# A change to a kernel

A Trainium2 kernel in raw Bass. Each change is traced through the code before it is run; then its result is given, and at the end why.

## The inputs

From the reference program:

~~~python
D_MODEL = 1024
BATCH = 1
SEQ = 256
DEPTH = 2
N_A_LAYERS = (DEPTH + 1) // 2
N_B_LAYERS = DEPTH // 2
N_DENSE = (DEPTH + 1) // 2
N_MOE = DEPTH // 2
MLA_HEADS = 8
QK_NOPE = 128
QK_ROPE = 64
V_HEAD = 128
Q_LORA = 384
KV_LORA = 256
ROPE_THETA = 10000.0
Q_BLOCK = 128
SWA_HEADS = 16
SWA_KV_HEADS = 2
SWA_HEAD_DIM = 64
WINDOW = 128
BLOCK = 128
REL_BUCKETS = 32
REL_MAX_DIST = 128
D_FF = 2816
N_EXPERTS = 8
TOP_K = 2
D_FF_EXPERT = 3584
EPS = 1e-6
NEG_INF = -1e30
kernel_name = "yoco_mla_swa_sink_t5_moe_trunk"
_drawn_inputs = setup_inputs
def setup_inputs(seed: int = 0) -> dict:
    key = jax.random.key(seed)
    ks = iter(jax.random.split(key, 40))
    f32 = jnp.float32
    def w(shape, fan_in):
        return jax.random.normal(next(ks), shape, f32) * (fan_in ** -0.5)
    def gain(shape):
        return 1.0 + 0.1 * jax.random.normal(next(ks), shape, f32)
    def small(shape, s=0.02):
        return s * jax.random.normal(next(ks), shape, f32)
    x = jax.random.normal(next(ks), (BATCH, SEQ, D_MODEL), f32)
    offset = jax.random.randint(next(ks), (BATCH, 1), 0, 1024, dtype=jnp.int32)
    positions = (offset + jnp.arange(SEQ, dtype=jnp.int32)[None, :]).astype(jnp.int32)
    kvw = SWA_KV_HEADS * SWA_HEAD_DIM
    return {
        "x": x,
        "positions": positions,
        "mla_w_in": w((N_A_LAYERS, D_MODEL, Q_LORA + KV_LORA + QK_ROPE), D_MODEL),
        "mla_g_q": gain((N_A_LAYERS, Q_LORA)),
        "mla_g_kv": gain((N_A_LAYERS, KV_LORA)),
        "mla_w_uq": w((N_A_LAYERS, Q_LORA, MLA_HEADS * (QK_NOPE + QK_ROPE)), Q_LORA),
        "mla_w_ukv": w((N_A_LAYERS, KV_LORA, MLA_HEADS * (QK_NOPE + V_HEAD)), KV_LORA),
        "mla_w_o": w((N_A_LAYERS, MLA_HEADS * V_HEAD, D_MODEL), MLA_HEADS * V_HEAD),
        "kv_g": gain((D_MODEL,)),
        "kv_w": w((D_MODEL, 2 * kvw), D_MODEL),
        "kv_b": small((2 * kvw,)),
        "swa_w_q": w((N_B_LAYERS, D_MODEL, SWA_HEADS * SWA_HEAD_DIM), D_MODEL),
        "swa_b_q": small((N_B_LAYERS, SWA_HEADS * SWA_HEAD_DIM)),
        "swa_sinks": small((N_B_LAYERS, SWA_HEADS), 0.5),
        "swa_w_o": w((N_B_LAYERS, SWA_HEADS * SWA_HEAD_DIM, D_MODEL), SWA_HEADS * SWA_HEAD_DIM),
        "swa_b_o": small((N_B_LAYERS, D_MODEL)),
        "rel_bias": small((REL_BUCKETS, SWA_HEADS), 0.5),
        "g_attn": gain((DEPTH, D_MODEL)),
        "g_ffn": gain((DEPTH, D_MODEL)),
        "ffn_w_gate": w((N_DENSE, D_MODEL, D_FF), D_MODEL),
        "ffn_w_up": w((N_DENSE, D_MODEL, D_FF), D_MODEL),
        "ffn_w_down": w((N_DENSE, D_FF, D_MODEL), D_FF),
        "moe_w_router": w((N_MOE, D_MODEL, N_EXPERTS), D_MODEL),
        "moe_w_gate": w((N_MOE, N_EXPERTS, D_MODEL, D_FF_EXPERT), D_MODEL),
        "moe_w_up": w((N_MOE, N_EXPERTS, D_MODEL, D_FF_EXPERT), D_MODEL),
        "moe_w_down": w((N_MOE, N_EXPERTS, D_FF_EXPERT, D_MODEL), D_FF_EXPERT),
        "g_final": gain((D_MODEL,)),
    }
def setup_inputs(seed=0):
    import zlib
    import numpy as np
    out = dict(_drawn_inputs(seed))
    spreads = {}
    factors = {'swa_b_q': 5.837, 'swa_sinks': 7.107}
    for name, (base, spread) in spreads.items():
        noise = np.random.default_rng([zlib.crc32(name.encode()), seed]).standard_normal(out[name].shape)
        drawn = base * np.exp(spread * noise) if base else spread * noise
        out[name] = __import__('jax').numpy.asarray(drawn.astype(out[name].dtype))
    for name, factor in factors.items():
        out[name] = (out[name] * factor).astype(out[name].dtype)
    return out
~~~

## The kernel

This version passes the check below. Parts that the changes do not touch are left out, as marked.

~~~python
from contextlib import ExitStack
import numpy as np
import concourse.bass as bass
from concourse import mybir
ALU = mybir.AluOpType
ACT = mybir.ActivationFunctionType
AX = mybir.AxisListType
F32 = mybir.dt.float32
F32R = mybir.dt.float32r
BF16 = mybir.dt.bfloat16
I32 = mybir.dt.int32
U32 = mybir.dt.uint32
P = 128
D = 1024
KD = D // P
S = 256
# ... lines 17 to 23 left out
AH, KVH, HD = 16, 2, 64
G = AH // KVH
SWA_SCALE = float(HD ** -0.5)
WINDOW = 128
BUCKETS = 32
DFF = 2816
# ... lines 30 to 36 stand in the diff
SWEEPS = -(-S // SLOTS)
ITEMS_MAX = NE * SWEEPS
# ... lines 39 to 44 stand in the diff
C_INV = C_THR + 1
C_MH = C_INV + HALF
C_N = C_MH + TT
# ... lines 48 to 75 left out
class Semaphores:
    def __init__(self, sem):
# ... lines 78 to 92 left out
        self.act_chain = sem("act_chain")
# ... lines 94 to 169 left out
        self.route_mask = sem("route_mask")
        self.gate_arg = sem("gate_arg")
# ... lines 172 to 182 stand in the diff
        self.y_ready_a = sem("y_ready_a")
        self.y_ready_v = sem("y_ready_v")
        self.y_last = sem("y_last")
        self.sel_ready = sem("sel_ready")
        self.gath_mm = sem("gath_mm")
        self.xgT_ready_a = sem("xgT_ready_a")
        self.xgT_ready_v = sem("xgT_ready_v")
        self.selg_ready = sem("selg_ready")
        self.sgt_mm = sem("sgt_mm")
        self.sgt_ready = sem("sgt_ready")
        self.scat_mm = sem("scat_mm")
        self.h_added = sem("h_added")
def build(nc, x, positions, w_in, g_q, g_kv, w_uq, w_ukv, w_o, kv_g, kv_w, kv_b, swa_w_q, swa_b_q,
          swa_sinks, swa_w_o, swa_b_o, rel_bias, g_attn, g_ffn, f_gate, f_up, f_down, w_router,
          e_gate, e_up, e_down, g_final, consts, out):
    with ExitStack() as ctx:
# ... lines 199 to 205 left out
        ps = ctx.enter_context(nc.psum_tensor("ps", [P, 8, 512], F32))
        s = Semaphores(lambda name: ctx.enter_context(nc.semaphore(name)))
        slot_landed = [s.slot0, s.slot1, s.slot2, s.slot3, s.slot4, s.slot5, s.slot6]
        ring = sb("ring", [P, RING, SLOT])
        h = sb("h", [P, TT, D])
        xn = sb("xn", [P, TT, D])
        xT = sb("xT", [P, KD, S])
        xT2 = sb("xT2", [P, KD, S])
        arena = sb("arena", [P, 12288])
# ... lines 215 to 230 left out
        ident = cst[:, C_ID:C_ID + P]
        def gcol(base, k):
            return vecT[:, base + k:base + k + 1]
        used = [0]
        def carve(n, pattern=None, **dims):
            v = arena[:, used[0]:used[0] + n]
            used[0] += n
            return v.rearrange(pattern, **dims) if pattern else v
# ... lines 239 to 257 left out
        used[0] = 2 * 6 * S
# ... lines 259 to 270 left out
        assert used[0] <= 12288
# ... lines 272 to 274 left out
        posk = sb("posk", [P, 96])
        tabs_h = sb("tabs_h", [P, 2, 64])
# ... lines 277 to 284 stand in the diff
        sv = carve(TT * P, "p (t n) -> p t n", t=TT)
        spT = carve(2 * 3 * P, "p (k n) -> p k n", k=2)
        grow = carve(D)
        assert used[0] <= BIAS0
        used[0] = BIAS0 + AH * 3 * P
        sstat = carve(8 * 2 * AH, "p (a b n) -> p a b n", a=8, b=2)
        soT = xT2
        bo_row = xn[:, 0, :]
        used[0] = 0
        sel = carve(TT * SLOTS, "p (t n) -> p t n", t=TT)
# ... lines 295 to 309 stand in the diff
        win, wuq, wukv, wo = (rows_of(w[0]) for w in (w_in, w_uq, w_ukv, w_o))
        fg, fu, fd = (rows_of(w[0]) for w in (f_gate, f_up, f_down))
        kvw, swq, swo = rows_of(kv_w), rows_of(swa_w_q[0]), rows_of(swa_w_o[0])
        stream = [
            ("win_q", win[:, :, 0:QL], KD, QL, s.latq_mm, 2),
            ("win_kv", win[:, :, QL:QL + KVL + ROPE], KD, KVL + ROPE, s.latkv_mm, 2),
# ... lines 316 to 331 left out
        NU = len(units)
# ... lines 333 to 336 left out
        def used_up(q):
            if units[q][0] == "d":
                return s.fdown_mm, 1 + max(n for n, d in enumerate(downs) if d[3] == q)
            return s.fgu_mm, sum(1 for u in units[:q + 1] if u[0] != "d")
# ... lines 341 to 352 left out
        def ffn_piece(kind, c):
            name, n, last = "f%s%d" % (kind, c), f_cols(c), units_of(kind, c)[-1]
# ... lines 355 to 362 left out
        stream += [
            ("kvw", kvw, KD, 256, s.sv_mm, 2),
            ("wq0", swq[:, 0:4, :], 4, D, s.sq_mm, 4),
            ("wq1", swq[:, 4:8, :], 4, D, s.sq_mm, 4),
            ("swo0", swo[:, :, 0:512], KD, 512, s.swo_mm, 4),
            ("swo1", swo[:, :, 512:1024], KD, 512, s.swo_mm, 4),
# ... lines 369 to 378 stand in the diff
            n = where[name]
            _, _, k, cols, _, _ = stream[n]
            return ring[:, slot_of[n], 0:k * cols].rearrange("p (k n) -> p k n", k=k)
        def weights_here(eng, name):
            n = where[name]
            eng.wait_ge(slot_landed[slot_of[n]], 16 * fill_of[n])
        def unit_of_weights(q):
            kind, c, k0, nk, cols = units[q]
# ... lines 387 to 410 stand in the diff
        def hidden_T_place(part, c, t):
            j0 = 0 if c < FCH - 1 else 4
            return part[:, j0:j0 + f_cols(c) // P, t * P:(t + 1) * P]
        def hidden_T_rows(part, c):
            j0 = 0 if c < FCH - 1 else 4
            return part[:, j0:j0 + f_cols(c) // P, :]
        def hidden_T_bank(c, t):
            c0 = 0 if c < FCH - 1 else t * f_cols(c)
# ... lines 419 to 423 left out
        def _(sp):
            for t, landed in enumerate((s.x_loaded0, s.x_loaded1)):
                sp.dma_start(h[:, t, :], x[0, t * P:(t + 1) * P, :]).then_inc(landed, 16)
# ... lines 427 to 438 left out
            sp.dma_start(cst[:], consts).then_inc(s.consts_loaded, 16)
            for dst, src in loads:
                sp.dma_start(dst, src, allow_slow_non_contiguous=dst.dtype == I32).then_inc(s.smalls_loaded, 16)
            for n, (name, src, k, cols, _, _) in enumerate(stream):
                old = earlier_fill(n, slot_of[n])
# ... lines 444 to 474 stand in the diff
            sp.wait_ge(s.counts_ready, 1)
            items = sp.value_load(n_items[0:1, 0:1], min_val=NE, max_val=ITEMS_MAX)
            for sweep in range(1, SWEEPS):
                with sp.If(items > sweep * NE):
                    with sp.Fori(0, NE) as e:
# ... lines 480 to 482 left out
            sp.wait_ge(s.out_stored, 32)
        @block.gpsimd
        def _(pool):
# ... lines 486 to 495 left out
            def rstd(dst, src, n=1):
                done[0] += 1
                pool.wait_ge(s.ms_ready, done[0])
                nc.gpsimd.tensor_tensor(stat[:, dst:dst + n], stat[:, src:src + n], cst[:, C_MH:C_MH + n], ALU.pow).then_inc(s.rstd_ready, 1)
# ... lines 500 to 504 left out
            for dst, src in more:
                pool.dma_start(dst, src).then_inc(s.biasrows_loaded, 16)
# ... lines 507 to 517 left out
            pool.dma_start(bo_row, swa_b_o[0:1, :].to_broadcast([P, D])).then_inc(s.rel_loaded, 16)
            pool.dma_start(grow, g_ffn[1:2, :].to_broadcast([P, D])).then_inc(s.rel_loaded, 16)
            pool.wait_ge(s.rel_loaded, 16 * 10)
            pool.wait_ge(s.xn_ready, 6)
            for t in range(TT):
                nc.gpsimd.tensor_tensor(h[:, t, :], h[:, t, :], bo_row, ALU.add).then_inc(s.bo_added, 1)
# ... lines 524 to 532 stand in the diff
            def squares(t):
                act.activation(xn[:, t, :], h[:, t, :], ACT.Square, accum_out=stat[:, t:t + 1]).then_inc(s.ssq_ready, 1)
# ... lines 535 to 539 left out
            act.copy(vecT[:], ps[:, 0, 0:V_N]).then_inc(s.vecT_ready, 1)
# ... lines 541 to 549 left out
            for u in range(8):
                if u == 2:
# ... lines 552 to 555 left out
                    act.copy(krT, ps[:, 1, 0:S]).then_inc(s.krT_ready, 1)
                act.wait_ge(s.qk_mm, u + 1)
                dst = qT if u < 4 else kT
                act.copy(dst[:, 2 * (u % 4):2 * (u % 4) + 2, :], ps[:, QK_BANK[u], :].rearrange("p (k n) -> p k n", k=2)).then_inc(s.qk_ready, 1)
            for n in range(4):
                t, half = n // 2, n % 2
                act.wait_ge(s.ukv_v_mm, n + 1)
                act.copy(v_rows[:, t, half * 512:(half + 1) * 512], ps[:, n, :]).then_inc(s.v_ready, 1)
# ... lines 564 to 590 left out
            for q in range(2, NU + 2):
                if q < NU:
                    w_hi_part(q)
                kind, c = units[q - 2][:2]
# ... lines 595 to 627 left out
            def spT_evac(i):
# ... lines 629 to 631 left out
                act.copy(spT[:, i % 2, :], ps[:, i % 2, 0:3 * P]).then_inc(s.spT_ready, 1)
            def swa_out(i):
                g, v = i // 2, i % 2
                part = 64 * (g % 2)
                act.wait_ge(s.spv_mm, i + 1)
                act.copy(soT[part:part + 64, 4 * v + g // 2, :], ps[part:part + 64, 6 + i % 2, 0:S]).then_inc(s.soT_ready, 1)
# ... lines 638 to 659 left out
            for t in range(TT):
                act.wait_ge(s.h_attn1, 2 * t + 2)
# ... lines 662 to 708 stand in the diff
                    act_item(i, False)
                with act.Else():
                    act_item(i, True)
            for t in range(TT):
                act.wait_ge(s.h_added, items * 4 + (2 * t + 3))
                act.activation(xT[:].rearrange("p k n -> p (k n)")[:, t * D:(t + 1) * D], h[:, t, :], ACT.Square,
                               accum_out=stat[:, t:t + 1]).then_inc(s.ssq_ready, 1)
            orow = out[0].rearrange("(t p) d -> t p d", p=P)
            for t in range(TT):
                act.wait_ge(s.xn_ready, 9 + t)
                act.dma_start(orow[t], xn[:, t, :]).then_inc(s.out_stored, 16)
        @block.tensor
        def _(pe):
# ... lines 722 to 728 left out
            pe.transpose(ps[:, 0, 0:V_N], vecs[:], ident[0:V_N, 0:V_N]).then_inc(s.vecT_mm, 1)
# ... lines 730 to 788 left out
            for n in range(4):
                t, half = n // 2, n % 2
# ... lines 791 to 800 left out
            def scores(i):
                b, part = i % 4, 64 * (i % 2)
# ... lines 803 to 859 left out
            def gu_passes(q, t):
                kind, c, k0, nk, cols = units[q]
# ... lines 862 to 864 left out
            def gu_unit(q):
                kind, c, k0, _, _ = units[q]
# ... lines 867 to 954 left out
            def sq_products(u):
# ... lines 956 to 959 left out
                for j in range(2):
                    g = 2 * u + j
                    for k in range(KD):
                        for v in range(KVH):
                            c0 = (v * G + g) * HD
# ... lines 965 to 967 left out
            def sscores(i):
# ... lines 969 to 973 left out
                b, part = 2 + i % 3, 64 * v
# ... lines 975 to 985 left out
            def spv(i):
# ... lines 987 to 990 left out
                part = 64 * (g % 2)
# ... lines 992 to 1004 left out
            def swo_product(n, tiles, first, last):
                t, half = n // 2, n % 2
# ... lines 1007 to 1055 left out
            pe.matmul(ps[:, 1, 8:16], tri, m1, start=False, stop=True)
            pe.matmul(ps[:, 1, 16:24], ones, m0, start=True, stop=False)
            pe.matmul(ps[:, 1, 16:24], ones, m1, start=False, stop=True).then_inc(s.route_cum_mm, 1)
# ... lines 1059 to 1065 stand in the diff
                thirds = [slots[:, 32 * j:32 * j + 32] for j in range(3)]
                for j in range(3):
                    pe.matmul(ps[32 * j:32 * j + 32, bank, :], thirds[j], left, start=first, stop=last)
                pe.matmul(ps[SLOTS:P, bank, :], thirds[2], right, start=first, stop=last)
                for j, cols in ((0, 0), (1, 0), (0, LASTQ), (1, LASTQ)):
# ... lines 1071 to 1104 stand in the diff
                pe.wait_ge(s.selg_ready, i * 2 + 3)
# ... lines 1106 to 1164 stand in the diff
            def link(ins):
                chain[0] += 1
                ins.then_inc(s.dve_chain, 1)
                dve.wait_ge(s.dve_chain, chain[0])
            squares, norms = [0], [0]
            def mean_squares(dst, src, width, n=1, tiles=1):
# ... lines 1171 to 1173 left out
                dve.tensor_scalar(stat[:, dst:dst + n], stat[:, src:src + n], 1.0 / width, EPS, ALU.mult, ALU.add).then_inc(s.ms_ready, 1)
            def norm_rows(t, gain=None):
                mean_squares(2 + t, t, D)
                dve.wait_ge(s.rstd_ready, norms[0])
                if gain is None:
                    dve.tensor_scalar(xn[:, t, :], h[:, t, :], stat[:, 4 + t:5 + t], None, ALU.mult).then_inc(s.xn_ready, 1)
                else:
                    dve.scalar_tensor_tensor(out=xn[:, t, :], in0=h[:, t, :], scalar=stat[:, 4 + t:5 + t], in1=gain,
                                             op0=ALU.mult, op1=ALU.mult).then_inc(s.xn_ready, 1)
            def evac_xT(n, t, off, dst, gain):
                dve.wait_ge(s.xT_mm, 2 * n + t + 1)
                for b in range(2):
                    src = ps[:, off + 2 * t + b, :].rearrange("p (k n) -> p k n", k=4)
                    o = dst[:, 4 * b:4 * b + 4, t * P:(t + 1) * P]
                    if gain is None:
                        dve.tensor_copy(o, src).then_inc(s.xT_ready, 1)
                    else:
                        g = vecT[:, gain + 4 * b:gain + 4 * b + 4].unsqueeze(2).to_broadcast([P, 4, P])
                        dve.tensor_tensor(o, src, g, ALU.mult).then_inc(s.xT_ready, 1)
# ... lines 1193 to 1295 left out
            def add_out(n, mm, done, bank=(0, 1, 2, 3)):
                t, half = n // 2, n % 2
# ... lines 1298 to 1307 left out
            def evac_xT_split(t):
                dve.wait_ge(s.xT_mm, 2 + t + 1)
                for b in range(2):
                    src = ps[:, 4 + 2 * t + b, :].rearrange("p (k n) -> p k n", k=4)
                    g = vecT[:, V_GF0 + 4 * b:V_GF0 + 4 * b + 4].unsqueeze(2).to_broadcast([P, 4, P])
                    dve.tensor_tensor(x_gained(t, b), src, g, ALU.mult).then_inc(s.xg_ready, 1)
                for b in range(2):
                    part = (slice(None), slice(4 * b, 4 * b + 4), slice(t * P, (t + 1) * P))
# ... lines 1316 to 1334 left out
            def bias_out(r):
                dve.wait_ge(s.bias_mm, r + 1)
                for dst, c0, nj, m, n in ((bias1, 0, 2, C_WIN, S), (bias0, 128, 1, C_WIN + P, P)):
                    src = ps[:, 7, c0:c0 + nj * 64].rearrange("p (j k h) -> p j k h", j=nj, k=4)
# ... lines 1339 to 1355 left out
            def ffn_add(n):
                c, t, half, _ = downs[n]
# ... lines 1358 to 1458 left out
            for w in range(SWEEPS):
                link(dve.tensor_scalar(slots[:, :, w * NE:(w + 1) * NE], cum, -1.0 - w * SLOTS, None, ALU.add))
                if w == 0:
                    for q in (s.sel_ready, s.selg_ready, s.hh_ready, s.y_ready_v, s.xgT_ready_v, s.h_added):
                        dve.sem_inc(q, 1)
                    for t in range(TT):
                        dve.tensor_scalar(sel[:, t, :], cst[:, C_IOTA:C_IOTA + SLOTS], slots[:, t, 0:1], None, ALU.is_equal).then_inc(s.sel_ready, 1)
# ... lines 1466 to 1471 left out
            for w in range(SWEEPS):
                wide_w = dve.tensor_scalar(wide[:, w * NE:(w + 1) * NE], counts, w * SLOTS + NARROW + 0.5, None, ALU.is_ge)
                if w < SWEEPS - 1:
                    link(wide_w)
# ... lines 1476 to 1482 stand in the diff
            link(dve.tensor_tensor(z[:, :, 4:5], z[:, :, 1:2], z[:, :, 3:4], ALU.mult))
            link(dve.tensor_tensor(g1, o1, z[:, :, 3:4].to_broadcast([P, TT, NE]), ALU.mult))
            link(dve.tensor_tensor(o2, o2, z[:, :, 4:5].to_broadcast([P, TT, NE]), ALU.mult))
# ... lines 1486 to 1488 left out
            items = dve.value_load(n_items[0:1, 0:1], min_val=NE, max_val=ITEMS_MAX)
            def add_rows(i, j):
                t, half = j // 2, j % 2
                dve.wait_ge(s.scat_mm, i * 4 + (j + 2))
                hv = h[:, t, half * 512:(half + 1) * 512]
                dve.tensor_tensor(hv, hv, ps[:, SCATTER_BANK[j], :], ALU.add).then_inc(s.h_added, 1)
            def dve_item(i, narrow):
                for j in range(4):
                    add_rows(i, j)
                dve.wait_ge(s.sgt_mm, i + 1)
                for t in range(TT):
                    dve.tensor_scalar(selg[:, t, :], iota, slots[:, t, bass.ds(i, 1)], gates[:, t, bass.ds(i, 1)], ALU.is_equal, ALU.mult).then_inc(s.selg_ready, 1)
# ... lines 1501 to 1524 stand in the diff
                    dve_item(i, False)
                with dve.Else():
                    dve_item(i, True)
            for j in range(4):
                add_rows(items, j)
# ... lines 1530 to 1550 left out
~~~

## The check

Each version is built for the chip and then run in the instruction-level simulator with its race detector on. The run must end, and the outputs must be finite and agree with the reference within bounds. A version can fail by a data race, a semaphore race, a deadlock, NaN or inf, wrong values, a read of memory that it has not written, or a refusal by the build. The simulator fills memory that was never written with NaN and refuses most reads of bytes that still belong to an earlier tile. The race detector takes semaphore waits and drains, with what follows from them, as order. Queue order serves between TensorE's matmuls and transposes, except in the row-tile case below; on another engine it does not order a compute instruction's write after an earlier compute instruction's read, whatever the distance. It also counts as data races, when nothing orders them, two engines on one PSUM bank and 32-partition quadrant, reads included; two matmuls from different row tiles of one tiling mode into one bank and quadrant; and two Pool instructions in which different Q7 cores both read or both write the same 16 partitions, the cores being counted from each operand's start partition. A wait on an engine's compute instruction covers its earlier compute instructions. Most reads of SBUF or PSUM bytes last written under another tensor's name are refused, padding included.

## Change 1, to the kernel above

~~~diff
--- before.py
+++ after.py
@@ -30,7 +30,10 @@
 FC = 512
 FCH = (DFF + FC - 1) // FC
 NE, DFE = 8, 3584
-ECH = DFE // FC
+HALF_F = DFE // 2
+CH = HALF_F // 4
+TILES = HALF_F // P
+GROUPS = ((0, 5), (5, 10), (10, TILES))
 SLOTS = 96
 NARROW = 64
 REST = SLOTS - NARROW
@@ -39,6 +42,9 @@
 LASTQ = 256
 RING = 7
 SLOT = 4096
+PIECE = HALF_F
+LAPS = 16
+FIRST_AT = 12
 C_ID, C_TRI, C_ONE, C_MLA, C_WIN, C_IOTA = 0, 128, 256, 384, 768, 1024
 C_E8 = C_IOTA + SLOTS
 C_THR = C_E8 + NE
@@ -172,11 +178,12 @@
         self.gate_exp = sem("gate_exp")
         self.route_cum_mm = sem("route_cum_mm")
         self.counts_ready = sem("counts_ready")
+        self.piece_landed = [sem("piece_landed%d" % n) for n in range(LAPS)]
         self.ahead_loaded = sem("ahead_loaded")
+        self.gu_read = sem("gu_read")
         self.gu_mm = sem("gu_mm")
         self.sg_ready = sem("sg_ready")
         self.hh_ready = sem("hh_ready")
-        self.hh_first = sem("hh_first")
         self.tr_mm = sem("tr_mm")
         self.hhT_ready = sem("hhT_ready")
         self.down_mm = sem("down_mm")
@@ -277,8 +284,10 @@
         tabs = sb("tabs", [P, 64])
         tab_parts = sb("tab_parts", [P, 3, 64], BF16)
         used[0] = 0
-        SCATTER_BANK = (7, 5, 6, 2)
+        SCATTER_BANK = (6, 7, 6, 7)
         SWO_BANK = (5, 3, 0, 1)
+        T_BANK = ((6, 7, 6), (0, 1, 2))
+        GATHER_BANK, DOWN_BANK = 4, 6
         Q_BANK = (0, 5, 5, 5)
         sqT = carve(G * S, "p (k n) -> p k n", k=G)
         skT = carve(S)
@@ -295,15 +304,14 @@
         selg = carve(TT * SLOTS, "p (t n) -> p t n", t=TT)
         sgt = carve(TT * P, "p (t n) -> p t n", t=TT)
         xgT = carve(KD * SLOTS, "p (k n) -> p k n", k=KD)
-        hh = carve(2 * FC, "p (a n) -> p a n", a=2)
-        sg = carve(2 * FC, "p (a n) -> p a n", a=2)
-        upl = carve(2 * FC, "p (a n) -> p a n", a=2)
-        hhT = carve(2 * 4 * SLOTS, "p (a j n) -> p a j n", a=2, j=4)
+        hh = carve(HALF_F)
+        sg = carve(2 * CH, "p (a n) -> p a n", a=2)
+        hhT = carve(2 * TILES * SLOTS, "p (a j n) -> p a j n", a=2, j=TILES)
         ysb = carve(D)
         gfin = xT2[:].rearrange("p k n -> p (k n)")[:, 0:D]
-        AHEAD = RING
-        ahead = arena[:, 12288 - SLOT:12288]
-        assert used[0] <= 12288 - SLOT
+        AHEAD = (LAPS, LAPS + 1)
+        ahead = arena[:, 12288 - 2 * PIECE:12288].rearrange("p (a n) -> p a n", a=2)
+        assert used[0] <= 12288 - 2 * PIECE
         BIAS_ROUNDS = S // 8
         def rows_of(w):
             return w.rearrange("(k p) n -> p k n", p=P)
@@ -369,10 +377,8 @@
         ]
         DENSE = len(stream)
         where = {t[0]: n for n, t in enumerate(stream)}
-        slot_of = [5, 6] + [n % 5 for n in range(DENSE - 2)]
+        slot_of = [5, 6] + [(n - (DENSE - 2)) % 5 for n in range(DENSE - 2)]
         fill_of = [sum(1 for m in range(n + 1) if slot_of[m] == slot_of[n]) for n in range(DENSE)]
-        expert_slots = [5, 6] + [slot_of[n] for n in range(DENSE - 5, DENSE)]
-        assert sorted(expert_slots) == list(range(RING))
         def earlier_fill(n, slot):
             return max([m for m in range(n) if slot_of[m] == slot], default=None)
         def w_of(name):
@@ -387,24 +393,30 @@
             w = w_of("f%s%d" % (kind, c))
             w = w[:, :, k0 * cols:(k0 + 1) * cols] if kind == "d" else w[:, k0:k0 + nk, :]
             return [w] + [v[:, q % 2, 0:nk * cols].rearrange("p (k n) -> p k n", k=nk) for v in (w_hi, w_lo)]
-        pieces = [("g", 0), ("u", 0), ("g", 1), ("u", 1)]
-        for c in range(2, ECH):
-            pieces += [("g", c), ("u", c), ("d", c - 2)]
-        pieces += [("d", ECH - 2), ("d", ECH - 1)]
+        pieces = [(kind, half, k) for half in range(2) for k in range(KD) for kind in "gu"]
+        pieces += [("d", half, part) for half in range(2) for part in range(8)]
         NP = len(pieces)
-        assert NP % RING == 0
+        assert NP % LAPS == 0
         ppos = {p_: m for m, p_ in enumerate(pieces)}
-        dense_fills = [slot_of.count(sl) for sl in range(RING)]
-        def piece_here(eng, i, kind, c):
-            m = ppos[(kind, c)]
-            sl = expert_slots[m % RING]
-            eng.wait_ge(slot_landed[sl], i * (16 * NP // RING) + 16 * (dense_fills[sl] + m // RING + 1))
-        def piece(kind, c):
-            sl = expert_slots[ppos[(kind, c)] % RING]
-            return ring[:, sl, :].rearrange("p (k n) -> p k n", k=4 if kind == "d" else KD)
+        whole = ring[:].rearrange("p a n -> p (a n)")
+        def place(m):
+            return PIECE * ((FIRST_AT + m) % LAPS)
+        def dense_under(m):
+            return range(place(m) // SLOT, (place(m) + PIECE - 1) // SLOT + 1)
+        def piece_here(eng, i, m):
+            eng.wait_ge(s.piece_landed[m % LAPS], i * (16 * NP // LAPS) + 16 * (m // LAPS + 1))
+        def piece(m):
+            return whole[:, place(m):place(m) + PIECE]
+        def down_row(r):
+            c0 = (place(2 * LAPS) + D * r) % (LAPS * PIECE)
+            return whole[:, c0:c0 + D]
+        def down_pieces(r):
+            return range(2 * LAPS + D * r // PIECE, 2 * LAPS + (D * r + D - 1) // PIECE + 1)
+        def last_down_row(m):
+            return (PIECE * (m + 1 - 2 * LAPS) - 1) // D
         eg = e_gate[0].rearrange("e (k p) f -> p e k f", p=P)
         eu = e_up[0].rearrange("e (k p) f -> p e k f", p=P)
-        ed = e_down[0].rearrange("e (k p) n -> p e k n", p=P)
+        ed = e_down[0].rearrange("e (a p j) n -> p e a (j n)", a=2, p=P)
         def x_gained(t, b):
             v = (fsg if t == 0 else fhh)[:, b, :]
             return v.rearrange("p (k n) -> p k n", k=4)
@@ -444,31 +456,39 @@
                 if old is not None:
                     sp.wait_ge(stream[old][4], stream[old][5])
                 sp.dma_start(w_of(name), src).then_inc(slot_landed[slot_of[n]], 16)
+            def piece_of_expert(m, expert):
+                kind, half, part = pieces[m]
+                if kind == "d":
+                    return ed[:, expert, half, part * PIECE:(part + 1) * PIECE]
+                return (eg if kind == "g" else eu)[:, expert, part, half * HALF_F:(half + 1) * HALF_F]
+            def room_for(i, m, first):
+                if m < LAPS:
+                    if not first:
+                        sp.wait_ge(s.down_mm, i * (2 * TILES) + (last_down_row(m + 2 * LAPS) + 2 - 2 * TILES))
+                        return
+                    for sl in dense_under(m):
+                        if sl >= 5:
+                            sp.wait_ge(*used_up(NU - 1))
+                        else:
+                            sp.wait_ge(*stream[earlier_fill(DENSE, sl)][4:6])
+                    return
+                kind, half, k = pieces[m - LAPS]
+                if kind == "u":
+                    return
+                if k < KD - 1:
+                    sp.wait_ge(s.gu_read, i * (2 * KD - 2) + (half * (KD - 1) + k + 2))
+                else:
+                    sp.wait_ge(s.gu_mm, i * 8 + (4 * half + 5))
             def load_item(i, expert, first):
-                for m, (kind, c) in enumerate(pieces):
-                    if first and m == RING - 2:
+                for m in range(NP):
+                    if first and m == 10:
                         sp.wait_ge(s.spT_mm, AH)
-                        k0, c0 = pieces[AHEAD]
-                        assert k0 == "g"
-                        sp.dma_start(ahead.rearrange("p (k n) -> p k n", k=KD),
-                                     eg[:, expert, :, c0 * FC:(c0 + 1) * FC]).then_inc(s.ahead_loaded, 16)
-                    if first and m == AHEAD:
+                        for n, ma in enumerate(AHEAD):
+                            sp.dma_start(ahead[:, n, :], piece_of_expert(ma, expert)).then_inc(s.ahead_loaded, 16)
+                    if first and m in AHEAD:
                         continue
-                    if m < RING:
-                        if first:
-                            old = earlier_fill(DENSE, expert_slots[m])
-                            sp.wait_ge(*(stream[old][4:6] if m >= 2 else used_up(NU - 1)))
-                        else:
-                            k0, c0 = pieces[m - RING + NP]
-                            sp.wait_ge(s.down_mm if k0 == "d" else s.gu_mm, i * ECH + (c0 + 2 - ECH))
-                    else:
-                        k0, c0 = pieces[m - RING]
-                        sp.wait_ge(s.down_mm if k0 == "d" else s.gu_mm, i * ECH + (c0 + 2))
-                    if kind == "d":
-                        src = ed[:, expert, 4 * c:4 * c + 4, :]
-                    else:
-                        src = (eg if kind == "g" else eu)[:, expert, :, c * FC:(c + 1) * FC]
-                    sp.dma_start(piece(kind, c), src).then_inc(slot_landed[expert_slots[m % RING]], 16)
+                    room_for(i, m, first)
+                    sp.dma_start(piece(m), piece_of_expert(m, expert)).then_inc(s.piece_landed[m % LAPS], 16)
             load_item(0, 0, True)
             with sp.Fori(1, NE) as i:
                 load_item(i, i, False)
@@ -524,9 +544,10 @@
             rstd_rows()
             pool.wait_ge(s.swo_mm, 4)
             pool.dma_start(gfin, g_final.rearrange("(a n) -> a n", a=1).to_broadcast([P, D])).then_inc(s.rel_loaded, 16)
-            pool.wait_ge(s.ahead_loaded, 16)
-            pool.wait_ge(s.gu_mm, 2)
-            nc.gpsimd.tensor_copy(ring[:, expert_slots[AHEAD % RING], :], ahead).then_inc(slot_landed[expert_slots[AHEAD % RING]], 16)
+            pool.wait_ge(s.ahead_loaded, 32)
+            pool.wait_ge(s.gu_read, 2)
+            for n, m in enumerate(AHEAD):
+                nc.gpsimd.tensor_copy(piece(m), ahead[:, n, :]).then_inc(s.piece_landed[m % LAPS], 16)
             rstd_rows()
         @block.scalar
         def _(act):
@@ -662,47 +683,46 @@
                 squares(t)
             act.wait_ge(s.gate_arg, 1)
             act.activation(rt[:, :, 49:50], rt[:, :, 48:49], ACT.Exp).then_inc(s.gate_exp, 1)
-            def silu_and_last(i, c, narrow):
-                a = c % 2
-                act.wait_ge(s.gu_mm, i * ECH + (c + 2))
-                act.wait_ge(s.hh_ready, i * (2 * ECH) + (2 * max(c - 1, 0) + 1))
+            def silu_part(i, n, narrow):
+                c, a = n % 4, n % 2
+                act.wait_ge(s.gu_mm, i * 8 + (n + 2))
+                act.wait_ge(s.hh_ready, i * 8 + max(n - 1, 0) + 1)
                 if narrow:
-                    act.activation(sg[0:NARROW, a, :], ps[0:NARROW, 2 * a, :], ACT.Silu).then_inc(s.sg_ready, 1)
-                    act.copy(upl[0:NARROW, a, :], ps[64:64 + NARROW, 2 * a + 1, :]).then_inc(s.sg_ready, 3)
+                    act.activation(sg[0:NARROW, a, :], ps[64:64 + NARROW, c, 0:CH], ACT.Silu).then_inc(s.sg_ready, 2)
                     return
-                act.activation(sg[0:SLOTS, a, :], ps[0:SLOTS, 2 * a, :], ACT.Silu).then_inc(s.sg_ready, 1)
-                act.copy(upl[0:NARROW, a, LASTQ:FC], ps[64:64 + NARROW, 2 * a + 1, 0:LASTQ]).then_inc(s.sg_ready, 1)
-                act.copy(upl[NARROW:SLOTS, a, :], ps[SLOTS:P, 2 * a, :]).then_inc(s.sg_ready, 2)
-            def hhT_evac(i, c, narrow):
-                act.wait_ge(s.tr_mm, i * ECH + (c + 2))
-                act.wait_ge(s.down_mm, i * ECH + (max(c - 1, 0) + 1))
+                q = 64 * (c % 2)
+                act.activation(sg[0:64, a, :], ps[q:q + 64, 4 + c // 2, 0:CH], ACT.Silu).then_inc(s.sg_ready, 1)
+                act.activation(sg[64:SLOTS, a, :], ps[SLOTS:P, c, 0:CH], ACT.Silu).then_inc(s.sg_ready, 1)
+            def hhT_evac(i, half, n, narrow):
+                act.wait_ge(s.tr_mm, i * 6 + (3 * half + n + 2))
                 m = NARROW if narrow else SLOTS
-                act.copy(hhT[:, c % 2, :, 0:m], ps[:, 4, 0:4 * SLOTS].rearrange("p (j n) -> p j n", j=4)[:, :, 0:m]).then_inc(s.hhT_ready, 1)
+                j0, j1 = GROUPS[n]
+                src = ps[:, T_BANK[half][n], 0:(j1 - j0) * SLOTS].rearrange("p (j n) -> p j n", j=j1 - j0)
+                act.copy(hhT[:, half, j0:j1, 0:m], src[:, :, 0:m]).then_inc(s.hhT_ready, 1)
             act.sem_inc(s.sg_ready, 1)
             act.sem_inc(s.hhT_ready, 1)
             act.sem_inc(s.y_ready_a, 1)
             act.sem_inc(s.sgt_ready, 1)
             act.wait_ge(s.gath_mm, 2)
-            act.copy(xgT[:, 4:8, :].rearrange("p k n -> p (k n)"), ps[:, 3, 0:4 * SLOTS]).then_inc(s.xgT_ready_a, 2)
+            act.copy(xgT[:, 4:8, :].rearrange("p k n -> p (k n)"), ps[:, GATHER_BANK + 1, 0:4 * SLOTS]).then_inc(s.xgT_ready_a, 2)
             act.wait_ge(s.counts_ready, 1)
             items = act.value_load(n_items[0:1, 0:1], min_val=NE, max_val=ITEMS_MAX)
             def act_item(i, narrow):
-                for c in range(ECH):
-                    silu_and_last(i, c, narrow)
-                    if c == 4:
-                        act.wait_ge(s.sgt_mm, i + 2)
-                        act.copy(sgt[0:SLOTS].rearrange("p t n -> p (t n)"), ps[0:SLOTS, 7, 0:S]).then_inc(s.sgt_ready, 1)
-                    if c >= 1:
-                        hhT_evac(i, c - 1, narrow)
+                act.wait_ge(s.sgt_mm, i + 2)
+                act.copy(sgt[0:SLOTS].rearrange("p t n -> p (t n)"), ps[0:SLOTS, 7, 0:S]).then_inc(s.sgt_ready, 1)
+                for half in range(2):
+                    for c in range(4):
+                        silu_part(i, 4 * half + c, narrow)
+                    for n in range(3):
+                        hhT_evac(i, half, n, narrow)
                 act.wait_ge(s.gath_mm, i + 3)
-                act.copy(xgT[:, 4:8, :].rearrange("p k n -> p (k n)"), ps[:, 3, 0:4 * SLOTS]).then_inc(s.xgT_ready_a, 1)
-                hhT_evac(i, ECH - 1, narrow)
-                act.wait_ge(s.down_mm, i * ECH + (ECH + 1))
+                act.copy(xgT[:, 4:8, :].rearrange("p k n -> p (k n)"), ps[:, GATHER_BANK + 1, 0:4 * SLOTS]).then_inc(s.xgT_ready_a, 1)
+                act.wait_ge(s.down_mm, i * (2 * TILES) + (2 * TILES + 1))
                 if narrow:
-                    act.copy(ysb[0:NARROW, 0:512], ps[0:NARROW, 5, :]).then_inc(s.y_ready_a, 1)
+                    act.copy(ysb[0:NARROW, 0:512], ps[0:NARROW, DOWN_BANK, :]).then_inc(s.y_ready_a, 1)
                     return
-                act.copy(ysb[NARROW:SLOTS, 512:1024], ps[SLOTS:P, 5, :]).then_inc(s.act_chain, 1)
-                act.copy(ysb[0:SLOTS, 0:512], ps[0:SLOTS, 5, :]).then_inc(s.y_ready_a, 1)
+                act.copy(ysb[NARROW:SLOTS, 512:1024], ps[SLOTS:P, DOWN_BANK, :]).then_inc(s.act_chain, 1)
+                act.copy(ysb[0:SLOTS, 0:512], ps[0:SLOTS, DOWN_BANK, :]).then_inc(s.y_ready_a, 1)
             with act.Fori(0, items) as i:
                 many = act.value_load(wide[0:1, bass.ds(i, 1)], min_val=0, max_val=1)
                 with act.If(many > 0):
@@ -1059,7 +1079,7 @@
             def gather():
                 for k in range(KD):
                     for t in range(TT):
-                        mm = pe.matmul(ps[:, 2 + k // 4, (k % 4) * SLOTS:(k % 4 + 1) * SLOTS], xn[:, t, k * P:(k + 1) * P], sel[:, t, :],
+                        mm = pe.matmul(ps[:, GATHER_BANK + k // 4, (k % 4) * SLOTS:(k % 4 + 1) * SLOTS], xn[:, t, k * P:(k + 1) * P], sel[:, t, :],
                                        start=(t == 0), stop=(t == TT - 1))
                 mm.then_inc(s.gath_mm, 1)
             def wide_step(bank, slots, left, right, first, last):
@@ -1071,34 +1091,60 @@
                     q = 32 * j + cols // 4
                     mm = pe.matmul(ps[q:q + 32, bank + 1, 0:LASTQ], thirds[j], right[:, cols:cols + LASTQ], start=first, stop=last)
                 return mm
-            def products(i, c, narrow):
-                a = c % 2
-                piece_here(pe, i, "g", c)
-                piece_here(pe, i, "u", c)
-                if c == 0:
+            def wide_products(i, half, k, lhs, wg, wu):
+                thirds = [lhs[:, 32 * j:32 * j + 32] for j in range(3)]
+                first, last = k == 0, k == KD - 1
+                def gates_of(c):
+                    for e in range(2):
+                        for j in range(2):
+                            q = 64 * e + 32 * j
+                            pe.matmul(ps[q:q + 32, 4 + c // 2, 0:CH], thirds[j], wg[:, (c + e) * CH:(c + e + 1) * CH], start=first, stop=last)
+                def ups_of(c):
+                    for j in range(3):
+                        pe.matmul(ps[32 * j:32 * j + 32, c, 0:CH], thirds[j], wu[:, c * CH:(c + 1) * CH], start=first, stop=last)
+                    mm = pe.matmul(ps[SLOTS:P, c, 0:CH], thirds[2], wg[:, c * CH:(c + 1) * CH], start=first, stop=last)
+                    if last:
+                        mm.then_inc(s.gu_mm, 1)
+                    return mm
+                for c in (0, 2):
+                    if first and half == 1:
+                        pe.wait_ge(s.hh_ready, i * 8 + (c + 3))
+                    gates_of(c)
+                    ups_of(c)
+                    mm = ups_of(c + 1)
+                return mm
+            def narrow_products(i, half, k, lhs, wg, wu):
+                for c in range(4):
+                    if k == 0 and half == 1:
+                        pe.wait_ge(s.hh_ready, i * 8 + (c + 2))
+                    cols = slice(c * CH, (c + 1) * CH)
+                    pe.matmul(ps[0:NARROW, c, 0:CH], lhs, wu[:, cols], start=(k == 0), stop=(k == KD - 1))
+                    mm = pe.matmul(ps[64:64 + NARROW, c, 0:CH], lhs, wg[:, cols], start=(k == 0), stop=(k == KD - 1))
+                    if k == KD - 1:
+                        mm.then_inc(s.gu_mm, 1)
+                return mm
+            def products(i, half, k, narrow):
+                mg, mu = ppos[("g", half, k)], ppos[("u", half, k)]
+                piece_here(pe, i, mg)
+                piece_here(pe, i, mu)
+                if half == 0 and k == 0:
                     pe.wait_ge(s.xgT_ready_a, i + 2)
                     pe.wait_ge(s.xgT_ready_v, i + 2)
-                if c == 1:
-                    pe.wait_ge(s.h_added, i * 4 + 5)
+                if narrow:
+                    mm = narrow_products(i, half, k, xgT[:, k, 0:NARROW], piece(mg), piece(mu))
                 else:
-                    pe.wait_ge(s.hh_ready, i * (2 * ECH) + (2 * max(c - 1, 0) + 1))
-                wg, wu = piece("g", c), piece("u", c)
-                for k in range(KD):
-                    if narrow:
-                        lhs = xgT[:, k, 0:NARROW]
-                        pe.matmul(ps[0:NARROW, 2 * a, :], lhs, wg[:, k, :], start=(k == 0), stop=(k == KD - 1))
-                        mm = pe.matmul(ps[64:64 + NARROW, 2 * a + 1, :], lhs, wu[:, k, :], start=(k == 0), stop=(k == KD - 1))
-                        continue
-                    mm = wide_step(2 * a, xgT[:, k, :], wg[:, k, :], wu[:, k, :], k == 0, k == KD - 1)
-                mm.then_inc(s.gu_mm, 1)
-            def scatter(i):
-                pe.wait_ge(s.y_ready_a, i + 1)
-                pe.wait_ge(s.y_ready_v, i + 1)
-                pe.wait_ge(s.sgt_ready, i + 1)
-                for j in range(4):
-                    t, half = j // 2, j % 2
-                    if j == 3:
-                        pe.wait_ge(s.xgT_ready_v, i + 2)
+                    mm = wide_products(i, half, k, xgT[:, k, :], piece(mg), piece(mu))
+                if k < KD - 1:
+                    mm.then_inc(s.gu_read, 1)
+            def scatter(i, t):
+                if t == 0:
+                    pe.wait_ge(s.y_ready_a, i + 1)
+                    pe.wait_ge(s.y_ready_v, i + 1)
+                    pe.wait_ge(s.sgt_ready, i + 1)
+                for half in range(2):
+                    j = 2 * t + half
+                    if t == 1:
+                        pe.wait_ge(s.h_added, i * 4 + (half + 2))
                     pe.matmul(ps[:, SCATTER_BANK[j], :], sgt[0:SLOTS, t, :], ysb[0:SLOTS, half * 512:(half + 1) * 512],
                               start=True, stop=True).then_inc(s.scat_mm, 1)
             def scatter_T(i):
@@ -1106,59 +1152,72 @@
                 pe.wait_ge(s.h_added, i * 4 + 5)
                 pe.transpose(ps[0:SLOTS, 7, 0:P], selg[:, 0, :], ident)
                 pe.transpose(ps[0:SLOTS, 7, P:2 * P], selg[:, 1, :], ident).then_inc(s.sgt_mm, 1)
-            def hidden_T(i, c):
-                pe.wait_ge(s.hh_ready, i * (2 * ECH) + (2 * c + 3))
-                pe.wait_ge(s.hhT_ready, i * ECH + (c + 1))
-                for j in range(4):
-                    mm = pe.transpose(ps[:, 4, j * SLOTS:(j + 1) * SLOTS], hh[0:SLOTS, c % 2, j * P:(j + 1) * P], ident[0:SLOTS, 0:SLOTS])
+            def hidden_T(i, half, n, narrow):
+                if n == 0:
+                    pe.wait_ge(s.hh_ready, i * 8 + (4 * half + 5))
+                if half == 0 and n == 1:
+                    pe.wait_ge(s.sgt_ready, i + 2)
+                if half == 0 and n == 2:
+                    pe.wait_ge(s.hhT_ready, i * 6 + 2)
+                j0, j1 = GROUPS[n]
+                for j in range(j0, j1):
+                    m = NARROW if narrow and j > j0 else SLOTS
+                    c0 = (j - j0) * SLOTS
+                    mm = pe.transpose(ps[:, T_BANK[half][n], c0:c0 + m], hh[0:m, :].rearrange("m (p j) -> m j p", j=TILES)[:, j, :], ident[0:m, 0:m])
                 mm.then_inc(s.tr_mm, 1)
-            def down(i, c, narrow):
-                piece_here(pe, i, "d", c)
-                pe.wait_ge(s.hhT_ready, i * ECH + (c + 2))
-                if c == 0:
-                    pe.wait_ge(s.y_ready_a, i + 1)
-                    pe.wait_ge(s.y_ready_v, i + 1)
-                    pe.wait_ge(s.h_added, i * 4 + 4)
-                w = piece("d", c)
-                for j in range(4):
-                    if narrow:
-                        lhs = hhT[:, c % 2, j, 0:NARROW]
-                        first, last = c == 0 and j == 0, c == ECH - 1 and j == 3
-                        pe.matmul(ps[0:NARROW, 5, :], lhs, w[:, j, 0:512], start=first, stop=last)
-                        mm = pe.matmul(ps[64:64 + NARROW, 6, :], lhs, w[:, j, 512:1024], start=first, stop=last)
-                        continue
-                    mm = wide_step(5, hhT[:, c % 2, j, :], w[:, j, 0:512], w[:, j, 512:1024],
-                                   c == 0 and j == 0, c == ECH - 1 and j == 3)
+            def down(i, half, j, narrow):
+                r = half * TILES + j
+                for m in down_pieces(r):
+                    if r == 0 or m not in down_pieces(r - 1):
+                        piece_here(pe, i, m)
+                if r == 0:
+                    pe.wait_ge(s.hhT_ready, i * 6 + 4)
+                elif half == 1 and j in (0, 5, 10):
+                    pe.wait_ge(s.hhT_ready, i * 6 + (5 + j // 5))
+                w = down_row(r)
+                first, last = r == 0, r == 2 * TILES - 1
+                if narrow:
+                    lhs = hhT[:, half, j, 0:NARROW]
+                    pe.matmul(ps[0:NARROW, DOWN_BANK, :], lhs, w[:, 0:512], start=first, stop=last)
+                    mm = pe.matmul(ps[64:64 + NARROW, DOWN_BANK + 1, :], lhs, w[:, 512:1024], start=first, stop=last)
+                else:
+                    mm = wide_step(DOWN_BANK, hhT[:, half, j, :], w[:, 0:512], w[:, 512:1024], first, last)
                 mm.then_inc(s.down_mm, 1)
-            for q in (s.gu_mm, s.tr_mm, s.down_mm, s.gath_mm, s.sgt_mm, s.scat_mm):
+            for q in (s.gu_mm, s.gu_read, s.tr_mm, s.down_mm, s.gath_mm, s.sgt_mm, s.scat_mm):
                 pe.sem_inc(q, 1)
             pe.wait_ge(s.sel_ready, 3)
             gather()
             pe.wait_ge(s.counts_ready, 1)
             items = pe.value_load(n_items[0:1, 0:1], min_val=NE, max_val=ITEMS_MAX)
             def pe_item(i, narrow):
-                scatter(i)
-                for c in range(ECH):
-                    products(i, c, narrow)
-                    if c == 4:
+                for k in range(KD):
+                    products(i, 0, k, narrow)
+                    if k == 0:
+                        scatter(i, 0)
+                    if k == 2:
+                        scatter(i, 1)
+                    if k == 5:
                         scatter_T(i)
-                    if c >= 1:
-                        hidden_T(i, c - 1)
-                    if c >= 2:
-                        down(i, c - 2, narrow)
+                for k in range(KD):
+                    products(i, 1, k, narrow)
+                    if k < 3:
+                        hidden_T(i, 0, k, narrow)
+                for j in range(TILES):
+                    down(i, 0, j, narrow)
+                    if j in (4, 9, 13):
+                        hidden_T(i, 1, j // 5 if j < 13 else 2, narrow)
                 pe.wait_ge(s.sel_ready, i * 2 + 5)
-                pe.wait_ge(s.hh_ready, i * (2 * ECH) + (2 * (ECH - 1) + 1))
                 gather()
-                hidden_T(i, ECH - 1)
-                down(i, ECH - 2, narrow)
-                down(i, ECH - 1, narrow)
+                for j in range(TILES):
+                    down(i, 1, j, narrow)
             with nc.Fori(0, items, engines=[mybir.EngineType.PE], hint_back_edge=True) as i:
                 many = pe.value_load(wide[0:1, bass.ds(i, 1)], min_val=0, max_val=1)
                 with pe.If(many > 0):
                     pe_item(i, False)
                 with pe.Else():
                     pe_item(i, True)
-            scatter(items)
+            scatter(items, 0)
+            scatter(items, 1)
         @block.vector
         def _(dve):
             chain = [0]
@@ -1476,7 +1535,7 @@
             wide_w.then_inc(s.counts_ready, 1)
             dve.wait_ge(s.counts_ready, 1)
             dve.wait_ge(s.gath_mm, 2)
-            dve.tensor_copy(xgT[:, 0:4, :].rearrange("p k n -> p (k n)"), ps[:, 2, 0:4 * SLOTS]).then_inc(s.xgT_ready_v, 1)
+            dve.tensor_copy(xgT[:, 0:4, :].rearrange("p k n -> p (k n)"), ps[:, GATHER_BANK, 0:4 * SLOTS]).then_inc(s.xgT_ready_v, 1)
             dve.wait_ge(s.gate_exp, 1)
             link(dve.tensor_scalar(z[:, :, 2:3], z[:, :, 1:2], 1.0, None, ALU.add))
             link(dve.reciprocal(z[:, :, 3:4], z[:, :, 2:3]))
@@ -1501,24 +1560,20 @@
                 dve.wait_ge(s.gath_mm, i + 2)
                 for t in range(TT):
                     dve.tensor_scalar(sel[:, t, :], iota, slots[:, t, bass.ds(i + 1, 1)], None, ALU.is_equal).then_inc(s.sel_ready, 1)
-                for c in range(ECH):
-                    a = c % 2
-                    dve.wait_ge(s.sg_ready, i * (4 * ECH) + (4 * c + 5))
-                    dve.wait_ge(s.tr_mm, i * ECH + (max(c - 1, 0) + 1))
-                    if narrow:
-                        dve.tensor_tensor(hh[0:NARROW, a, :], sg[0:NARROW, a, :], upl[0:NARROW, a, :], ALU.mult).then_inc(s.hh_ready, 2)
-                    else:
-                        dve.tensor_tensor(hh[0:NARROW, a, 0:LASTQ], sg[0:NARROW, a, 0:LASTQ], ps[0:NARROW, 2 * a + 1, 0:LASTQ], ALU.mult).then_inc(s.hh_first, 1)
-                        dve.tensor_tensor(hh[0:NARROW, a, LASTQ:FC], sg[0:NARROW, a, LASTQ:FC], upl[0:NARROW, a, LASTQ:FC], ALU.mult).then_inc(s.hh_ready, 1)
-                        dve.tensor_tensor(hh[NARROW:SLOTS, a, :], sg[NARROW:SLOTS, a, :], upl[NARROW:SLOTS, a, :], ALU.mult).then_inc(s.hh_ready, 1)
+                for n in range(8):
+                    half, c, a = n // 4, n % 4, n % 2
+                    m = NARROW if narrow else SLOTS
+                    dve.wait_ge(s.sg_ready, i * 16 + (2 * n + 3))
+                    dve.wait_ge(s.tr_mm, i * 6 + (3 * half + 1))
+                    dve.tensor_tensor(hh[0:m, c * CH:(c + 1) * CH], sg[0:m, a, :], ps[0:m, c, 0:CH], ALU.mult).then_inc(s.hh_ready, 1)
                 dve.wait_ge(s.gath_mm, i + 3)
-                dve.tensor_copy(xgT[:, 0:4, :].rearrange("p k n -> p (k n)"), ps[:, 2, 0:4 * SLOTS]).then_inc(s.xgT_ready_v, 1)
-                dve.wait_ge(s.down_mm, i * ECH + (ECH + 1))
+                dve.tensor_copy(xgT[:, 0:4, :].rearrange("p k n -> p (k n)"), ps[:, GATHER_BANK, 0:4 * SLOTS]).then_inc(s.xgT_ready_v, 1)
+                dve.wait_ge(s.down_mm, i * (2 * TILES) + (2 * TILES + 1))
                 if narrow:
-                    dve.tensor_copy(ysb[0:NARROW, 512:1024], ps[64:64 + NARROW, 6, :]).then_inc(s.y_ready_v, 1)
+                    dve.tensor_copy(ysb[0:NARROW, 512:1024], ps[64:64 + NARROW, DOWN_BANK + 1, :]).then_inc(s.y_ready_v, 1)
                 else:
-                    dve.tensor_copy(ysb[0:NARROW, 512:768], ps[0:NARROW, 6, 0:LASTQ]).then_inc(s.y_last, 1)
-                    dve.tensor_copy(ysb[0:NARROW, 768:1024], ps[64:64 + NARROW, 6, 0:LASTQ]).then_inc(s.y_ready_v, 1)
+                    dve.tensor_copy(ysb[0:NARROW, 512:768], ps[0:NARROW, DOWN_BANK + 1, 0:LASTQ]).then_inc(s.y_last, 1)
+                    dve.tensor_copy(ysb[0:NARROW, 768:1024], ps[64:64 + NARROW, DOWN_BANK + 1, 0:LASTQ]).then_inc(s.y_ready_v, 1)
             with dve.Fori(0, items) as i:
                 many = dve.value_load(wide[0:1, bass.ds(i, 1)], min_val=0, max_val=1)
                 with dve.If(many > 0):
~~~

### Trace

1. The hunks, in order.
- Constants: HALF_F=1792, CH=448, TILES=14, GROUPS, PIECE=1792, LAPS=16, FIRST_AT=12; `ECH` goes.
- Semaphores: 16 `piece_landed` and `gu_read` come, `hh_first` goes.
- Banks: scatter (6,7,6,7), hidden transposes (6,7,6) and (0,1,2), gather 4/5, down 6/7.
- Arena: one `hh` of 1792, `sg` 2x448, `hhT` 2x14x96, no `upl`; `ahead` holds two pieces.
- Stream: `slot_of` is rotated; 48 flat pieces; a new `ed` layout.
- SP: `room_for` and `load_item`. Pool: two copies after `gu_read`.
- ACT: `silu_part`, `hhT_evac`, the sgt copy first. PE: products by half and k, split scatter, grouped transposes, down by row. DVE: eight products, new banks.

2. Space. sel 192 + selg 192 + sgt 256 + xgT 768 = 1408; hh to 3200, sg to 4096, hhT (2688) to 6784, ysb to 7808. The limit is 12288-3584=8704, so the assert holds. The 896 floats of slack are 3.5 KiB per partition, and the arena itself does not grow. The new `ahead`, 8704 to 12288, lies inside the old 8192 to 12288 and keeps `sp.wait_ge(s.spT_mm, AH)`.

3. Ring geometry. 16*1792=28672=7*4096. place(0)=21504, place(4)=0, place(15)=19712. The down rows start at place(32)=21504=21*1024 and 28672=28*1024, so no row wraps in the middle. Sixteen down pieces hold 28672 floats, exactly 28 rows.

4. Does the down weight order match the hidden one? `ed` puts f = 1792a + 14p + j on partition p, row j. The transpose takes `"m (p j) -> m j p"` at j, columns 14p+j of the half. They match.

5. First fill over the dense slots. The last stream entries kvw, wq0, wq1, swo0, swo1 get slots 0..4, since index DENSE-1 gives -1%5=4. Piece 6 spans slots 0 and 1 and waits for both. Piece 15 spans 4 and 5: it waits swo_mm 4 and `used_up(NU - 1)`, the guard that slots 5 and 6 had before. Omitted dense code reading `slot_of` cannot be checked; the printed users compute through it.

6. Refill, item 0. m=18 replaces m=2, (g,0,1), and waits gu_read>=3: initial 1 plus k=0 and k=1. m=30 replaces k=7 and waits gu_mm>=5, or 1+4. m=32 replaces (g,1,0) and waits gu_read>=9, or 1+7+1. m=46 waits gu_mm>=9. Each "u" follows its "g", whose wait covers both reads because the increment sits on the last matmul of that k. TensorE matmuls complete in program order, as the Trainium skill states in its TensorE page, so that increment is sound.

7. Next item: m=0 replaces piece 32, last row 1791//1024=1. The wait at i=1 is down_mm >= 28+1+2-28=3, which is initial 1 plus rows 0 and 1. m=15 replaces 47, row 27, and needs 29. Correct.

8. Landing counts: each `piece_landed` gets three fills, 48 per item, matching 16*NP//LAPS. Could two fills be in flight on one semaphore? Fill m+16 is issued only after PE waited for and read m, so not. Lines 480 to 482 are left out; the load call for later sweeps is not visible.

9. The Pool copies of pieces 16 and 17 write place(0) and place(1) after `gu_read` 2, when k=0 has been read, and after ahead_loaded 32, both DMAs. PE waits 32 on each semaphore: DMA 16 plus Pool 16. SP's m=32 comes at gu_read 9, after PE read the Pool data. Closed.

10. Wide products. Bank 4 holds the gates of chunks 0 and 1 for slots 0..63 at partitions 0 and 64, bank 5 those of chunks 2 and 3; the ups and the last gate third (96:128) sit in bank c. ACT reads exactly those with q=64*(c%2). Each bank and quadrant has one group, so no `start` clears another's. At the last k, gu_mm for c=0 fires while PE goes to bank 1 and then 5, not to the banks ACT and DVE read.

11. Half 1, k=0: c=0 waits hh_ready i*8+3, so chunks 0 and 1 are read and both gate quadrant pairs of bank 4 are free. c=2 waits i*8+5. Narrow chunk c waits c+2. All four come before `start=True`.

12. The sg buffers: silu n=2 waits hh_ready 2, so product 0 has read buffer 0. DVE waits sg_ready 2n+3, both wide activations or the narrow increment of 2. hh in half 1 waits tr_mm i*6+4, after all three transposes of half 0. Those run at k=0..2, while the half-1 gu_mm arrives at k=7, so there is no circular wait.

13. Banks 6 and 7. scatter j=0,1 wait for both y_ready; j=2,3 wait h_added i*4+2 and +3, the adds on the same bank. scatter_T waits +5 before bank 7. hidden_T n=0 follows it, n=1 waits sgt_ready i+2, n=2 waits hhT_ready i*6+2 for bank 6. down row 0 waits i*6+4, so both banks are evacuated.

14. Banks 0..2 for half 1: n=0 waits hh_ready i*8+9, all chunks read. down half 1 waits 5, 6, 7 on hhT_ready, so the evacuations precede the next item's products. Gather into 4 and 5 comes after the same hh_ready 9; the next products wait both xgT_ready i+2. The first gather comes after sel_ready 3; the evacuations around it are partly omitted, and the printed DVE evacuations come earlier.

15. Is there a wait cycle at an item's start? ACT first waits sgt_mm i+2. PE reaches scatter_T after k=5 needing only DVE adds, selg and weights, with no silu of this item. ACT then copies sgt and PE goes on. The sgt overwrite follows scatter(i,1), since sgt_mm comes later on PE. At the end ACT evacuates half 1 before the gather copy, and PE down needs just those.

16. Narrow stale rows: does `hh[0:m]` with m=96 at j0 read unwritten rows? Columns 1408 to 3200 of the same arena lie under sqT, skT, sv and spT, used in attention. Rows 64:96 only reach output columns 64:96, which ACT skips with `0:m`. ysb rows 64:96 are multiplied by zero selection weights; 6784 to 7808 lies inside the bias area for any BIAS0 the asserts allow (4352 to 5888). Its writes are partly omitted, and no printed line leaves it unwritten.

17. The exit: scatter(items,0) and (items,1) need h_added items*4+2 and +3, supplied by `add_rows(items, j)`. ACT's y copies wait down_mm i*28+29, which is 1+28. The transposes fill at most 5*96=480 columns, within a bank.

18. Weighing: every counter, bank handover and ring offset resolves. The riskiest new access is the Pool copy into the ring over pieces 0 and 1, closed by `pool.wait_ge(s.gu_read, 2)` and `piece_here`. Next is the reuse of banks 6 and 7, closed by the h_added, sgt_ready and hhT_ready waits. The residual risk lies in omitted lines. The forecast is that the version passes.

Verdict before the run: it passes the check (chance of passing: 86 in 100).

### Result

The version passed the check. It also gave the right result on a Trainium2 chip.

## Why change 1 passed

A near version failed with a data race:

~~~text
RaceCondition: Single-core race (core 0)
READ(arena) without proper synchronization with prior op WRITE(arena) which is DVE instruction #541, but this READ is only synchronized with DVE instructions through #540.
Prior Instruction I-6164 : DVE TensorCopy wait:S[gath_mm]>=2 out=[dt.float32@arena_set+640:[[12288, 128], [1, 384]]] in=[dt.float32@ps_set+2048:[[4096, 128], [1, 384]]]  update:S[xgT_ready_v]++1
[cut]
~~~

From that version to this one:

~~~diff
--- before.py
+++ after.py
@@ -1128,4 +1128,7 @@
                 piece_here(pe, i, mg)
                 piece_here(pe, i, mu)
+                if half == 0 and k == 0:
+                    pe.wait_ge(s.xgT_ready_a, i + 2)
+                    pe.wait_ge(s.xgT_ready_v, i + 2)
                 if narrow:
                     mm = narrow_products(i, half, k, xgT[:, k, 0:NARROW], piece(mg), piece(mu))
~~~

The easiest place to break was the first product of an item. PE reads `xgT[:, k, :]`, which DVE and ACT copy from gather banks 4 and 5, and wide products overwrite those banks. `pe.wait_ge(s.xgT_ready_a, i + 2)` and its `_v` twin, under `half == 0 and k == 0`, keep both safe. At i=0 each needs 2: ACT's copy adds 2; DVE's start increment and copy give 1+1.

The near version lacks those waits. Its message names DVE #541, the TensorCopy of 384 columns from ps+2048 (bank 4) into arena+640. 192+192+256=640 is where `xgT` starts, so this is its first half. The message is cut before the reader; likely it is a first-item product matmul. Likely the cover through #540 comes from `counts_ready`, which `wide_w` raises just before that copy. Neither the gather's own completion nor `piece_here` orders PE after the copy.

The deciding rule, stated in the check and by the message, is that a cross-engine read needs a semaphore wait covering the write. The Trainium skill's overview says engines synchronize only through semaphores. Before change 1 the same waits stood under `if c == 0:`. The bank 4/5 overwrite without them was not named by the printed message.

The trace in hindsight. The forecast was right. Step 14 decided it, citing both waits, but only for the banks; the first item's `xgT` data and its counts were not traced.

Step 15, "needing only DVE adds, selg and weights", is false: k=0 also waits `xgT_ready_a` and `xgT_ready_v`, and scatter waits both y_ready and `sgt_ready`. "PE down needs just those" omits `piece_here`.

Step 17, "scatter(items,0) and (items,1) need h_added", is false for t=0; that wait stands under `if t == 1`.

Step 16, "the asserts allow (4352 to 5888)": printed asserts give only 4352; 5888 follows from the arena size.

Steps 5, 8, 14 and 16 leaned on left-out lines; the pass settles them for the check, and the chip's right result agrees for that run.

To carry over. When a product loop is reordered from column chunks to k steps, check that its first matmul still waits for the copies that fill its stationary operand, and count those semaphores for the first item.
